# A change to a kernel

A Trainium2 kernel in raw Bass. Each change is traced through the code before it is run; then its result is given, and at the end why.

## The inputs

From the reference program:

~~~python
D_MODEL = 1024
BATCH = 1
SEQ = 512
DEPTH = 2
GRID_W = 64
CTX_LEN = 256
N_MIXERS = 4
F32 = jnp.float32
RMS_EPS = 1e-6
L2_EPS = 1e-6
ROPE_BASE = 10000.0
NA_HEADS = 16
NA_HEAD_DIM = D_MODEL // NA_HEADS
NA_WIN_ROWS = 8
NA_WIN_COLS = 16
GDN_HEADS = 8
GDN_HEAD_DIM = D_MODEL // GDN_HEADS
GDN_WIDTH = GDN_HEADS * GDN_HEAD_DIM
GDN_CONV = 3
GDN_CHUNK = 64
DIFF_HEADS = 8
DIFF_HEAD_DIM = D_MODEL // (2 * DIFF_HEADS)
DIFF_Q_BLOCK = 128
HY_ORDER = 2
HY_CONV = 3
HY_EMB_DIM = 33
HY_FILTER_WIDTH = 64
HY_MAX_DECAY = math.log(1e-2) / 0.3
HY_MIN_DECAY = math.log(1e-2) / 1.5
FFN_DIM = 2816
MOE_EXPERTS = 8
MOE_TOP_K = 2
MOE_FFN_DIM = 1408
kernel_name = 'hybrid_latent_diffusion_block'
~~~

The reference program's inputs, by name, type and shape:

~~~text
x: float32 [1, 512, 1024]
c: float32 [1, 1024]
ctx: float32 [1, 256, 1024]
c_ctx: float32 [1024]
ada_w: float32 [2, 1024, 6144]
ada_b: float32 [2, 6144]
norm_g: float32 [2, 2, 1024]
na_w_qkv: float32 [1024, 3072]
na_q_norm: float32 [64]
na_k_norm: float32 [64]
na_rpb: float32 [16, 15, 31]
na_w_o: float32 [1024, 1024]
gdn_w_qkv: float32 [1024, 3072]
gdn_conv: float32 [3, 3072]
gdn_w_gate: float32 [1024, 1024]
gdn_w_beta: float32 [2, 1024, 8]
gdn_w_decay: float32 [2, 1024, 8]
gdn_a_log: float32 [2, 8]
gdn_dt_bias: float32 [2, 8]
gdn_out_norm: float32 [128]
gdn_w_o: float32 [1024, 1024]
diff_w_qkv: float32 [1024, 3072]
diff_q_norm: float32 [64]
diff_k_norm: float32 [64]
diff_lambda: float32 [4, 64]
diff_out_norm: float32 [128]
diff_w_o: float32 [1024, 1024]
hy_w_in: float32 [1024, 3072]
hy_conv: float32 [3, 3072]
hy_filt_w1: float32 [33, 64]
hy_filt_b1: float32 [64]
hy_filt_freq: float32 [2, 64]
hy_filt_w2: float32 [64, 64]
hy_filt_b2: float32 [64]
hy_filt_w3: float32 [64, 4096]
hy_filt_b3: float32 [4096]
hy_skip: float32 [2, 1024]
hy_w_o: float32 [1024, 1024]
ffn_w_in: float32 [1, 1024, 5632]
ffn_w_out: float32 [1, 2816, 1024]
moe_router: float32 [1, 1024, 8]
moe_w_in: float32 [1, 8, 1024, 2816]
moe_w_out: float32 [1, 8, 1408, 1024]
~~~

## The kernel

This version passes the check below. Parts that the changes do not touch are left out, as marked.

~~~python
from contextlib import ExitStack
import numpy as np
import concourse.bass as bass
from concourse import mybir
F32 = mybir.dt.float32
U32 = mybir.dt.uint32
ALU = mybir.AluOpType
ACT = mybir.ActivationFunctionType
AX = mybir.AxisListType
P = 128
D = 1024
KD = D // P
CTX, LAT = 256, 512
TOK = CTX + LAT
GRID_R, GRID_C = 8, 64
BANK = 512
EPS = 1e-6
SLOT = 4096
SLOTS = 4
# ... lines 20 to 29 left out
WIN_SHIFT = (16, 8, 0)
# ... lines 31 to 36 left out
C_IDENT = 0
C_MEAN = C_IDENT + P
C_HALF = C_MEAN + P
C_ONES = C_HALF + P
# ... lines 41 to 54 left out
C_EPS = C_SLOT + 2 * P
# ... lines 56 to 58 left out
def constants():
    c = np.zeros((P, C_ALL), np.float32)
    i = np.arange(P)
    row, col = i[:, None], i[None, :]
# ... lines 63 to 67 left out
    for v, (block, start) in enumerate(((0, 0), (1, 8), (3, 32))):
# ... lines 69 to 93 left out
S_C = 0
S_ADAB = S_C + 2 * KD
# ... lines 96 to 138 left out
    m.ht = sb("hidden", KD * TOK)
    m.ring = sb("weight_ring", SLOTS * SLOT)
    m.work = sb("work", 19500)
    m.const = sb("constants", C_ALL)
    m.small = sb("small_inputs", S_ALL)
    m.mod = sb("modulation", 2 * 48 * 2)
    m.moda = sb("modulation_scale", 2 * 2 * KD * 2)
    m.sc = sb("silu_c", 2 * KD)[:, :]
    m.sc32 = sb("silu_c_wide", 32 * KD)[:, :].rearrange("p (k v) -> p k v", k=KD)
    m.psum = [ctx.enter_context(nc.psum_tensor(f"bank{i}", [P, BANK], F32)) for i in range(8)]
    m.X = m.xt[:, :].rearrange("p (k t) -> p k t", k=KD)
    m.H = m.ht[:, :].rearrange("p (k t) -> p k t", k=KD)
    m.MOD = m.mod[:, :].rearrange("p (l c k v) -> p l c k v", l=2, c=6, k=KD)
    m.MODA = m.moda[:, :].rearrange("p (l n k v) -> p l n k v", l=2, n=2, k=KD)
    return m
def cut(m, at, cols):
    return m.work[:, at:at + cols]
def const(m, at, cols=P):
    return m.const[:, at:at + cols]
def semaphores(m, phase, names):
    return [m.ctx.enter_context(m.nc.semaphore(f"{phase}_{n}")) for n in names.split()]
def slot(m, n):
    return m.ring[:, n * SLOT:(n + 1) * SLOT]
ADA_EARLY = BANK // P
# ... lines 163 to 166 left out
def load_and_modulation(m):
    nc, dram = m.nc, m.dram
    (small_in, turned, even_out, odd_out, silu_c, acc_ok, modulated, mod_sum, mod_scale) = semaphores(
        m, "in", "small_in turned even_out odd_out silu_c acc_ok modulated mod_sum mod_scale")
    tile_in = semaphores(m, "in", " ".join(f"tile_in{t}" for t in range(6)))
    slab_in = semaphores(m, "in", " ".join(f"slab_in{n}" for n in range(SLOTS + 1)))
    raw = cut(m, 0, 6 * D).rearrange("p (t d) -> p t d", t=6)
    sig = cut(m, 6 * D, 2 * KD)
    VEC_SLABS = (0, 2, 4)
    acc = cut(m, 6 * D + 2 * KD, len(VEC_SLABS) * 2 * BANK).rearrange("p (s v n) -> p s v n", s=len(VEC_SLABS), v=2)
    ident = const(m, C_IDENT)
    lat = dram["x"][0].rearrange("(r c) d -> c r d", c=GRID_C)
    adaw = dram["ada_w"].rearrange("l (k p) n -> l p k n", p=P)
# ... lines 180 to 183 left out
        def _(sp):
            sp.dma_start(m.small[:, :], dram["small"]).then_inc(small_in, 16)
            sp.dma_start(m.const[:, :], dram["const"]).then_inc(small_in, 16)
            for t in range(6):
                src = dram["ctx"][0, t * P:(t + 1) * P, :] if t < 2 else lat[16 * (t - 2):16 * (t - 1)]
                sp.dma_start(raw[:, t, :], src).then_inc(tile_in[t], 16)
            for s in range(SLOTS + 1):
                src = adaw[0][:, :, s * BANK:(s + 1) * BANK] if s < SLOTS else adaw[1][:, :, 0:BANK]
                sp.dma_start(slab(s), src).then_inc(slab_in[s], 16)
# ... lines 193 to 221 left out
        def _(act):
            act.wait_ge(small_in, 32)
            nc.scalar.activation(sig, m.small[:, S_C:S_C + 2 * KD], ACT.Sigmoid).then_inc(silu_c, 1)
            for n in range(1, 12, 2):
                act.wait_ge(turned, n + 1)
                nc.scalar.copy(m.X[:, 4:8, (n // 2) * P:(n // 2 + 1) * P],
                               m.psum[n % 6][:, :].rearrange("p (k t) -> p k t", k=4)).then_inc(odd_out, 1)
# ... lines 229 to 256 left out
def norm_modulate(m, name, layer, norm, first=0, ahead=None):
# ... lines 258 to 261 left out
    even_sq, odd_sq, summed, root, rstd_ok, scaled, hidden = m.norm_sems
# ... lines 263 to 271 left out
    with nc.Block() as block:
        if ahead:
            @block.sync
            def _(sp):
                ahead(sp)
        @block.gpsimd
        def _(pool):
            for k in range(0, KD, 2):
                if k >= SQ:
                    pool.wait_ge(summed, summed_0 + k - SQ + 1)
                nc.gpsimd.tensor_tensor(sq[:, k % SQ, first:TOK], m.X[:, k, first:TOK], m.X[:, k, first:TOK],
                                        ALU.mult).then_inc(even_sq, 1)
        @block.tensor
        def _(pe):
            for k in range(KD):
                pe.wait_ge((even_sq, odd_sq)[k % 2], (even_0, odd_0)[k % 2] + k // 2 + 1)
                for b, (t0, t1, _) in enumerate(parts):
                    mm = nc.tensor.matmul(m.psum[b][:, 0:t1 - t0], const(m, C_MEAN), sq[:, k % SQ, t0:t1],
                                          start=(k == 0), stop=(k == KD - 1))
                mm.then_inc(summed, 1)
        @block.scalar
        def _(act):
            for k in range(1, KD, 2):
                if k >= SQ:
                    act.wait_ge(summed, summed_0 + k - SQ + 1)
                nc.scalar.activation(sq[:, k % SQ, first:TOK], m.X[:, k, first:TOK], ACT.Square).then_inc(odd_sq, 1)
            act.wait_ge(summed, summed_0 + KD)
            for b, (t0, t1, _) in enumerate(parts):
                nc.scalar.activation(rstd[:, t0:t1], m.psum[b][:, 0:t1 - t0], ACT.Sqrt,
                                     bias=const(m, C_EPS, 1)).then_inc(root, 1)
            for k in range(KD):
                act.wait_ge(scaled, scaled_0 + k + 1)
                for t0, t1, v in parts:
                    nc.scalar.activation(m.H[:, k, t0:t1], norm_x[:, k, t0:t1], ACT.Identity, bias=m.MOD[:, layer, 3 * norm, k, v:v + 1],
                                         scale=m.MODA[:, layer, norm, k, v:v + 1]).then_inc(hidden, 1)
        @block.vector
        def _(dve):
            dve.wait_ge(root, root_0 + len(parts))
            nc.vector.reciprocal(rstd[:, first:TOK], rstd[:, first:TOK]).then_inc(rstd_ok, 1)
            dve.wait_ge(rstd_ok, rstd_0 + 1)
            for k in range(KD):
                nc.vector.tensor_tensor(norm_x[:, k, first:TOK], m.X[:, k, first:TOK], rstd[:, first:TOK],
                                        ALU.mult).then_inc(scaled, 1)
# ... lines 315 to 324 left out
        src = bass.AP(tensor=m.dram["bias"].tensor, offset=(pair * 2 + h) * (BIAS_DC * DR), ap=[[DR, 16], [1, 8], [1, BIAS_RUN]])
# ... lines 326 to 334 left out
def neighbourhood_attention(m, ahead):
# ... lines 336 to 338 left out
     mod_scale) = semaphores(
# ... lines 340 to 342 left out
    w_in, bias_in = m.na_w_in, m.na_bias_in
    ada_in = semaphores(m, "na", "ada_in0 ada_in1 ada_in2 ada_in3")
    at = [0]
# ... lines 346 to 358 left out
    S = area(4 * BANK).rearrange("p (s h n) -> p s h n", s=2, h=2)
# ... lines 360 to 363 left out
    adaw = dram["ada_w"].rearrange("l (k p) n -> l p k n", p=P)
# ... lines 365 to 369 left out
    BATCHES = ((0, 4), (4, 6))
    NORM = {3: 0, 5: 1}
    ADA_SLABS = 2
    ADA_STEP, ADA_SUM_STEP = 1, 2
    ada_steps = ring_steps(2 * ADA_SLABS, 4)
    ada_rows = m.ring[:, SLOT + 3 * KD * P + 4 * P:2 * SLOT]
    def ada_slab(s):
        return m.ring[:, 2 * SLOT + s * KD * WIN:2 * SLOT + (s + 1) * KD * WIN].rearrange("p (k n) -> p k n", k=KD)
    def raw(t):
        c = (t // 4) * SLOT + 3 * KD * P + (t % 4) * 2 * P
        return m.ring[:, c:c + 2 * P]
# ... lines 381 to 390 left out
    with nc.Block() as block:
        @block.sync
        def _(sp):
            def shift_v(u):
                sp.dma_start(vs[0:64, :, :], v[64:128, u, 2:5, :]).then_inc(shifted, 16)
                sp.dma_start(vs[64:128, :, :], v[0:64, u, 3:6, :]).then_inc(shifted, 16)
            sp.wait_ge(v_out, 6)
            shift_v(0)
            def body(i, u, pair, more):
                if more:
                    sp.wait_ge(bias_used, pair + 1)
                    load_attention_bias(m, sp, pair + 1)
                if not isinstance(i, int):
                    sp.wait_ge(projected, pair * 6 + 6)
                    load_attention_weights(m, sp, u, pair + 2)
                for j in range(ADA_SLABS):
                    s, _, _, before = ada_steps[u * ADA_SLABS + j]
                    sp.wait_ge(ada_used, i * (2 * ADA_SLABS) + before)
                    col = pair * (WIN * ADA_SLABS) + (2 * D + WIN * j)
                    sp.dma_start(ada_slab(s), adaw[0][:, :, bass.ds(col, WIN)]).then_inc(ada_in[s], 16)
                if not more:
                    sp.wait_ge(flipped, NA_PAIRS * 3)
                    sp.wait_ge(ada_summed, NA_PAIRS)
                    ahead(sp)
                if more:
                    sp.wait_ge(v_out, pair * 6 + 12)
                    sp.wait_ge(weighted, pair * N + 2 * N)
                    shift_v(1 - u)
            pairs(sp, body)
        @block.gpsimd
        def _(pool):
# ... lines 422 to 426 left out
            def bias(n, u):
                h, var = divmod(n, 3)
                src = table[:, h, :].rearrange("p (c r) -> p c r", r=DR)
                last = 47 - WIN_SHIFT[var]
# ... lines 431 to 444 left out
            def body(i, u, pair, more):
                if not more:
                    return
                for t in range(6):
                    square(t, pair + 1)
                    if t == 0:
                        pool.wait_ge(bias_in, pair * 32 + 64)
                    bias(t, 1 - u)
                pool.wait_ge(bias_ready, pair * 6 + 12)
                pool.sem_inc(bias_used, 1)
            pairs(pool, body)
        @block.tensor
        def _(pe):
# ... lines 458 to 512 left out
            def body(i, u, pair, more):
# ... lines 514 to 519 left out
                for n in range(N):
# ... lines 521 to 561 left out
                    if lat:
                        near, first = [(v[:, u], 2), (vs, 0), (vs, 1), (v[:, u], 4)][j]
# ... lines 564 to 573 left out
        def _(act):
            act.sem_inc(turned_out, 2)
            e64 = const(m, C_EPS + 1, 1)
            def take_raw(t, pair, u):
                act.wait_ge(projected, pair * 6 + (t + 1))
                nc.scalar.copy(raw(t), m.psum[6][:, 0:2 * P]).then_inc(raw_out, 1)
                nc.scalar.copy(v[:, u, t, :], m.psum[6][:, 2 * P:3 * P]).then_inc(v_out, 1)
            def take_root(batch, pair):
                t0, t1 = BATCHES[batch]
                act.wait_ge(summed, pair * 6 + t1)
                nc.scalar.activation(rstd[:, t0:t1], ss[:, t0:t1], ACT.Sqrt, bias=e64).then_inc(root, 1)
            def take_flipped(g, pair, u):
                act.wait_ge(flipped, pair * 3 + (g + 1))
                nc.scalar.activation(q[:, u, 2 * g * P:2 * (g + 1) * P], m.psum[7][:, 0:2 * P], ACT.Identity, scale=gain)
                nc.scalar.copy(k_[:, u, 2 * g * P:2 * (g + 1) * P], m.psum[7][:, 2 * P:4 * P]).then_inc(qk_ready, 1)
            def exp(n, pair):
                for h in range(2):
                    b = 4 * (2 * (n % 2) + h)
                    act.wait_ge(maxed, (pair * N + n) * 2 + h + 1)
                    nc.scalar.activation(S[:, n % 2, h, 0:cols(n)], S[:, n % 2, h, 0:cols(n)], ACT.Exp,
                                         bias=stats[:, b:b + 1], accum_out=stats[:, b + 2:b + 3]).then_inc(exped, 1)
# ... lines 595 to 602 left out
            def body(i, u, pair, more):
                for n in range(N):
# ... lines 605 to 616 left out
                    for h in range(2):
                        act.wait_ge(turned, (pair * N + n) * 2 + h + 1)
                        act.wait_ge(weighted, pair * N + n + N)
                        nc.scalar.copy(PT[:, h, 0:cols(n)], m.psum[2 + h][:, 0:cols(n)]).then_inc(turned_out, 1)
                    if n == ADA_STEP:
                        act.wait_ge(ada_used, i * (2 * ADA_SLABS) + (2 * ADA_SLABS + (u + 1) * ADA_SLABS))
                        nc.scalar.copy(ada_rows, m.psum[7][:, :]).then_inc(ada_out, 1)
# ... lines 624 to 630 left out
        def _(dve):
            dve.sem_inc(out_copied, 2)
            nc.vector.tensor_tensor(gain, m.small[:, S_QN:S_QN + 1], m.small[:, S_QN + 1:S_QN + 2], ALU.mult).then_inc(qk_gain, 1)
            dve.wait_ge(qk_gain, 1)
            nc.vector.tensor_scalar(gain, gain, float(NA_HD) ** 0.5, None, ALU.mult).then_inc(qk_gain, 1)
            def sums(t, pair):
                dve.wait_ge(squared, pair * 6 + (t + 1))
                nc.vector.tensor_reduce(ss[:, t], sq.rearrange("p (g n) -> p g n", g=4), AX.X, ALU.add).then_inc(summed, 1)
            def scale(batch, pair):
                t0, t1 = BATCHES[batch]
                dve.wait_ge(root, pair * 2 + (batch + 1))
                nc.vector.reciprocal(rstd[:, t0:t1], rstd[:, t0:t1]).then_inc(inv, 1)
# ... lines 643 to 647 left out
            def stage(n, pair, u):
# ... lines 649 to 653 left out
                for h in range(2):
                    dve.wait_ge(scored, (pair * N + n) * 2 + h + 1)
                    if j < 4:
                        nc.vector.tensor_tensor(S[:, n % 2, h, CTX:BANK], m.psum[h][:, CTX:BANK], bm[:, u, h, WIN_VARIANT[j], :],
                                                ALU.add).then_inc(biased, 1)
                    nc.vector.tensor_copy(S[:, n % 2, h, 0:CTX], m.psum[h][:, 0:CTX]).then_inc(staged, 1)
                for h in range(2):
# ... lines 661 to 664 left out
                    nc.vector.tensor_reduce(stats[:, b:b + 1], S[:, n % 2, h, 0:cols(n)], AX.X, ALU.max, negate=True).then_inc(maxed, 1)
# ... lines 666 to 679 left out
            def body(i, u, pair, more):
                for n in range(N):
# ... lines 682 to 697 left out
                    if n == 3:
                        dve.wait_ge(weighted, pair * N + FIRST_LAT + N)
                        dve.wait_ge(ada_summed, pair + 1)
                        nc.vector.tensor_copy(m.O[:, bass.ds(pair, 1), 0:CTX], m.psum[5][:, 0:CTX].unsqueeze(1))
                        groups, first = 2 * ADA_SLABS, 2 * KD
                        b = m.small[:, bass.ds(pair * groups + (S_ADAB + first), groups)].unsqueeze(2).broadcast_to([P, groups, 2])
                        nc.vector.tensor_tensor(
                            m.mod[:, bass.ds(pair * (2 * groups) + 2 * first, 2 * groups)].rearrange("p (g v) -> p g v", v=2),
                            m.psum[5][:, CTX:CTX + 2 * groups].rearrange("p (g v) -> p g v", v=2), b, ALU.add).then_inc(mod_sum, 1)
                        dve.wait_ge(mod_sum, pair + 1)
                        dve.sem_inc(out_copied, 1)
                    if more and n == 5:
                        scale(1, pair + 1)
                dve.wait_ge(weighted, pair * N + 2 * N)
                nc.vector.tensor_copy(m.O[:, bass.ds(pair, 1), CTX:TOK], m.psum[4][:, :].unsqueeze(1)).then_inc(out_copied, 1)
            pairs(dve, body)
            modulation_scale(m, 0, 1).then_inc(mod_scale, 1)
def ring_steps(n_slabs, n_slots):
    steps = []
    for j in range(n_slabs):
        same = [x for x in range(n_slabs) if x % n_slots == j % n_slots]
        at = same.index(j)
        before = n_slabs + same[at - 1] + 1 if at else same[-1] + 1
        steps.append((j % n_slots, len(same), at + 1, before))
    return steps
def projection_ahead(m, name, weight):
    m.w_o_in = semaphores(m, name, "w_in0 w_in1")
    w = weight.rearrange("(k p) n -> p k n", p=P)
    def ahead(sp):
        for s in range(2):
            sp.dma_start(slot(m, s).rearrange("p (k n) -> p k n", k=KD), w[:, :, s * BANK:(s + 1) * BANK]).then_inc(m.w_o_in[s], 16)
    return ahead
def project_to_residual(m, name, layer, first, load=None):
    nc = m.nc
    w_in = m.w_o_in
    product, added = semaphores(m, name, "product added")
    parts = [(CTX, TOK, 0)] + ([(0, CTX, 1)] if first == 0 else [])
    with nc.Block() as block:
        if load:
            @block.sync
            def _(sp):
                load(sp)
        @block.tensor
        def _(pe):
            for g in range(KD):
                pe.wait_ge(w_in[g // 4], 16)
                if g >= 4:
                    pe.wait_ge(added, (g - 3) * len(parts))
                ws = slot(m, g // 4).rearrange("p (k n) -> p k n", k=KD)
                for b, (t0, t1, _) in enumerate(parts):
                    for k in range(KD):
                        mm = nc.tensor.matmul(m.psum[2 * (g % 4) + b][:, 0:t1 - t0], ws[:, k, (g % 4) * P:(g % 4 + 1) * P],
                                              m.O[:, k, t0 - m.O_first:t1 - m.O_first], start=(k == 0), stop=(k == KD - 1))
                    mm.then_inc(product, 1)
        @block.vector
        def _(dve):
            for g in range(KD):
                for b, (t0, t1, v) in enumerate(parts):
                    dve.wait_ge(product, g * len(parts) + b + 1)
                    nc.vector.scalar_tensor_tensor(out=m.X[:, g, t0:t1], in0=m.psum[2 * (g % 4) + b][:, 0:t1 - t0],
                                                   scalar=m.MOD[:, layer, 2, g, v:v + 1], in1=m.X[:, g, t0:t1],
                                                   op0=ALU.mult, op1=ALU.add).then_inc(added, 1)
def swiglu_chunk(m, s):
    return slot(m, s)[:, 0:2 * KD * P].rearrange("p (s k n) -> p s k n", s=2, k=KD)
def load_swiglu_chunk(m, sp, c, column):
    wi = m.dram["ffn_w_in"][0].rearrange("(k p) (s n) -> p s k n", p=P, s=2)
    for ab in range(2):
        sp.dma_start(swiglu_chunk(m, c)[:, ab], wi[:, ab, :, column]).then_inc(m.ffn_w_in[c], 16)
def swiglu_ahead(m):
    m.ffn_w_in = semaphores(m, "ffn", "w_in0 w_in1")
    def ahead(sp):
        for c in range(2):
            load_swiglu_chunk(m, sp, c, slice(c * P, (c + 1) * P))
    return ahead
def swiglu(m):
# ... lines 773 to 898 stand in the diff
    back, = semaphores(m, "reorder", "back")
    tmp = cut(m, 0, KD * LAT).rearrange("p (k t) -> p k t", k=KD)
    with nc.Block() as block:
        @block.vector
        def _(dve):
            for k in range(KD):
                nc.vector.tensor_copy(tmp[:, k, :].rearrange("p (r c) -> p r c", c=GRID_C),
                                      m.X[:, k, CTX:TOK].rearrange("p (c r) -> p r c", r=GRID_R)).then_inc(copied, 1)
        @block.scalar
        def _(act):
            for k in range(KD):
                act.wait_ge(copied, k + 1)
                nc.scalar.copy(m.X[:, k, CTX:TOK], tmp[:, k, :]).then_inc(back, 1)
def experts(m):
    nc, dram = m.nc, m.dram
    EK = EFF // P
    SLABS = 6
    TURNS = 2 * EXPERTS
    HALF = 2 * P
    I32 = mybir.dt.int32
    w_in = semaphores(m, "moe", "w_in0 w_in1 w_in2 w_in3 w_in4 w_in5")
    out_in = semaphores(m, "moe", "out_in0 out_in1")
    gathered = semaphores(m, "moe", "gathered0 gathered1")
    scattered = semaphores(m, "moe", "scattered0 scattered1")
    (logits, logits_row, logits_turned, h_turned, h_even, h_odd, x_rows, rows_out, h_stored, rows_stored, gain_rows, gain_out, logits_ok, top,
     weights, route_exp, routed, ranked, rank_ok, table_ok, now_ok, built, picked, idx_ok, idx_kept, x_turned, x_out, product, silu_ok, gated,
     summed, sum_out, gate_ok, pool_go, ys_free) = semaphores(
        m, "moe", "logits logits_row logits_turned h_turned h_even h_odd x_rows rows_out h_stored rows_stored gain_rows gain_out logits_ok top "
                  "weights route_exp routed ranked rank_ok table_ok now_ok built picked idx_ok idx_kept x_turned x_out product silu_ok gated "
                  "summed sum_out gate_ok pool_go ys_free")
    at = [0]
    def area(cols):
        at[0] += cols
        assert at[0] <= 19500
        return cut(m, at[0] - cols, cols)
    IN = KD * BANK
    slab_4, slab_5 = area(IN), area(IN)
    HT = slab_4.rearrange("p (t d) -> p t d", t=4)
    RT = slab_5.rearrange("p (t d) -> p t d", t=4)
    XR = area(2 * D).rearrange("p (b d) -> p b d", b=2)
    XG = area(KD * HALF).rearrange("p (k s) -> p k s", k=KD)
    sa = area(2 * HALF).rearrange("p (u n) -> p u n", u=2)
    GT = area(EK * HALF).rearrange("p (k s) -> p k s", k=EK)
    SEL = area(4 * HALF).rearrange("p (t s) -> p t s", t=4)
    YS = area(2 * D).rearrange("p (b d) -> p b d", b=2)
    lg, top8 = (area(4 * 8).rearrange("p (t e) -> p t e", t=4) for _ in range(2))
    idx = area(4 * 8).bitcast(U32).rearrange("p (t e) -> p t e", t=4)
    chosen = area(5 * 8).rearrange("p (t e) -> p t e", t=5)
    eq = area(2 * 4 * 8).rearrange("p (w t e) -> p w t e", w=2, t=4)
    late, place = (area(4 * 8).rearrange("p (t e) -> p t e", t=4) for _ in range(2))
    small = area(4 * 4).rearrange("p (w t) -> p w t", w=4)
    table = area(3 * (TURNS + 1) * 4).rearrange("p (c e t) -> p c e t", c=3, e=TURNS + 1)
    count = area(EXPERTS + 1)
    county = area(EXPERTS + 1).bitcast(I32)
    now = area(3 * 4).rearrange("p (c t) -> p c t", c=3)
    row_next, row_now = (area(2).bitcast(I32) for _ in range(2))
    gate_next, gate_now = area(2), area(2)
    lrow = XR[:, 1, 0:LAT]
    out_pieces = (m.ht[:, 0:EK * BANK].rearrange("p (k n) -> p k n", k=EK), m.xt[:, 0:EK * BANK].rearrange("p (k n) -> p k n", k=EK))
    gain = (m.ht[:, EK * BANK:(EK + 1) * BANK], m.xt[:, EK * BANK:(EK + 1) * BANK])
    def in_slab(s):
        return (slab_4, slab_5)[s - SLOTS] if s >= SLOTS else slot(m, s)
    hidden = dram["hidden_rows"]
    wi = dram["moe_w_in"].rearrange("l e (k p) (s n) -> (l e) p s k n", p=P, s=2)
    wo = dram["moe_w_out"].rearrange("l e (k p) n -> (l e) p k n", p=P)
    ident = const(m, C_IDENT)
    B = m.psum
# ... lines 966 to 968 left out
    def rounds(eng, turn):
        eng.wait_ge(table_ok, 2)
        most = eng.value_load(county[0:1, EXPERTS:EXPERTS + 1], min_val=0, max_val=LAT)
        with eng.Fori(0, EXPERTS) as e:
            mine = eng.value_load(county[0:1, bass.ds(e, 1)], min_val=0, max_val=LAT)
# ... lines 974 to 977 left out
        with eng.If(most > HALF):
            with eng.Fori(EXPERTS, TURNS) as it:
                turn(it, 2)
    with nc.Block() as block:
        @block.sync
        def _(sp):
            def load_slab(e, j):
                n = width(j)
                dst = in_slab(j)[:, 0:KD * 2 * n].rearrange("p (s k n) -> p s k n", k=KD, s=2)
                for ab in range(2):
                    sp.dma_start(dst[:, ab], wi[bass.ds(e, 1), :, ab, :, j * HALF:j * HALF + n].rearrange("o p k n -> (o p) k n"))\
                        .then_inc(w_in[j], 16)
            def load_out(e, j):
                sp.dma_start(out_pieces[j], wo[bass.ds(e, 1), :, :, j * BANK:(j + 1) * BANK].rearrange("o p k n -> (o p) k n"))\
                    .then_inc(out_in[j], 16)
            def turn(it, e):
                for j in range(SLABS):
                    sp.wait_ge(product, it * EK + min(2 * j + 2, EK))
                    load_slab(e, j)
                for j in range(2):
                    sp.wait_ge(summed, it * 2 + j + 1)
# ... lines 999 to 1018 left out
        def _(pool):
            pool.sem_inc(ys_free, 1)
            def gather():
                for b in range(2):
                    nc.gpsimd.indirect_dma_start(out=XR[:, b, :], out_offset=None, in_=hidden,
                                                 in_offset=bass.IndirectOffsetOnAxis(ap=row_next[:, b:b + 1], axis=0)).then_inc(gathered[b], 16)
            def scatter(b):
                nc.gpsimd.indirect_dma_start(out=m.out[0], out_offset=bass.IndirectOffsetOnAxis(ap=row_now[:, b:b + 1], axis=0),
                                             in_=YS[:, b, :], in_offset=None, compute_op=ALU.add).then_inc(scattered[b], 16)
            def turn(it):
                pool.wait_ge(idx_ok, it + 2)
                pool.wait_ge(x_turned, it * 4 + 4)
                pool.sem_inc(pool_go, 1)
# ... lines 1032 to 1034 left out
                pool.sem_inc(pool_go, 1)
# ... lines 1036 to 1039 left out
                pool.sem_inc(ys_free, 1)
# ... lines 1041 to 1057 left out
        def _(pe):
            pe.sem_inc(product, EK)
            pe.sem_inc(summed, 2)
# ... lines 1061 to 1103 left out
            def turn(it, nb):
# ... lines 1105 to 1113 left out
                for c in range(EK):
                    if c % 2 == 0:
                        pe.wait_ge(w_in[c // 2], it * 32 + 32)
# ... lines 1117 to 1286 left out
class Steps:
    def __init__(self, sem, names):
        self.sem, self.names, self.next = sem, names, 0
# ... lines 1290 to 1298 left out
    def before(self, head, name):
# ... lines 1300 to 1302 left out
TILES = 6
# ... lines 1304 to 1317 left out
def delta_net(m):
    nc, dram = m.nc, m.dram
    w_in = m.gdn_w_in
    gate_in, pre_pe, pre_act, pre_dve = semaphores(m, "gdn", "gate_in pre_pe pre_act pre_dve")
    at = [0, SLOT]
# ... lines 1323 to 1340 left out
    S, DM = tiles(PROBLEMS, CH), tiles(PROBLEMS, CH)
# ... lines 1342 to 1361 left out
    small = m.small
    B = m.psum
# ... lines 1364 to 1382 left out
    SCAN, OUT = 4, 6
# ... lines 1384 to 1424 left out
    with nc.Block() as block:
        @block.sync
        def _(sp):
            def body(h, prep, scan):
                if prep and scan:
                    sp.wait_ge(pe_step, TE.before(h, "v"))
                    load_head_weights(m, sp, h)
                if scan:
                    sp.wait_ge(pe_scan_step, TS.before(h - 1, "gate"))
                    sp.dma_start(W[:, 3], wg[:, :, bass.ds((h - 1) * P, P)]).then_inc(gate_in, 16)
            turns(sp, body)
        @block.tensor
        def _(pe):
# ... lines 1438 to 1463 left out
            def body(h, prep, scan):
                first = not scan
# ... lines 1466 to 1695 left out
        def _(act):
# ... lines 1697 to 1715 left out
            def body(h, prep, scan):
# ... lines 1717 to 1805 left out
        def _(pool):
            pool.sem_inc(pool_step, GP.credit)
            def body(h, prep, scan):
# ... lines 1809 to 1861 left out
        def _(dve):
# ... lines 1863 to 1893 left out
            def body(h, prep, scan):
# ... lines 1895 to 1921 left out
                def value_rows(r):
                    n0 = 3 * r
                    t0 = n0 % TILES
# ... lines 1925 to 2045 left out
    for engine in (TE, SC, VE, GP, TS, SS, VS):
# ... lines 2047 to 2065 left out
def kernel(**inputs):
# ... lines 2067 to 2073 left out
    dram = {n: nc.dram_tensor(f"in_{n}", a.shape, mybir.dt.from_np(a.dtype), kind="ExternalInput").ap()
            for n, a in arrays.items()}
    out = nc.dram_tensor("out", (1, LAT, D), F32, kind="ExternalOutput").ap()
    dram["hidden_rows"] = nc.dram_tensor("hidden_rows", (LAT, D), F32, kind="Internal").ap()
# ... lines 2078 to 2080 left out
~~~

## The check

Each version is built for the chip and then run in the instruction-level simulator with its race detector on. The run must end, and the outputs must be finite and agree with the reference within bounds. A version can fail by a data race, a semaphore race, a deadlock, NaN or inf, wrong values, a read of memory that it has not written, or a refusal by the build. The simulator fills memory that was never written with NaN and refuses most reads of bytes that still belong to an earlier tile. The race detector takes semaphore waits and drains, with what follows from them, as order. Queue order serves between TensorE's matmuls and transposes, except in the row-tile case below; on another engine it does not order a compute instruction's write after an earlier compute instruction's read, whatever the distance. It also counts as data races, when nothing orders them, two engines on one PSUM bank and 32-partition quadrant, reads included; two matmuls from different row tiles of one tiling mode into one bank and quadrant; and two Pool instructions in which different Q7 cores both read or both write the same 16 partitions, the cores being counted from each operand's start partition. A wait on an engine's compute instruction covers its earlier compute instructions. Most reads of SBUF or PSUM bytes last written under another tensor's name are refused, padding included.

## Change 1, to the kernel above

~~~diff
--- before.py
+++ after.py
@@ -773,126 +773,313 @@
     nc, dram = m.nc, m.dram
     FK = FFN // P
     CHUNKS = 2
+    HT = TOK // 2
+    HK, HF = KD // 2, FK // 2
     w_in = m.ffn_w_in
     out_in = semaphores(m, "ffn", "out_in0 out_in1 out_in2 out_in3")
-    product, gated, silu_ok, out_product, added, acc_ok, mod_sum, mod_scale = semaphores(
-        m, "ffn", "product gated silu_ok out_product added acc_ok mod_sum mod_scale")
+    product, gated, silu_ok, added, acc_ok, mod_sum, mod_scale, copied, weights_ok, tokens_ok, late_ok, summed, ada_product = semaphores(
+        m, "ffn", "product gated silu_ok added acc_ok mod_sum mod_scale copied weights_ok tokens_ok late_ok summed ada_product")
     ada_in = semaphores(m, "ffn", "ada_in0 ada_in1")
     ADA = 2
     assert ADA_EARLY + ADA * FK == 48
     G = cut(m, 0, FK * TOK).rearrange("p (k t) -> p k t", k=FK)
-    sa = cut(m, FK * TOK, 2 * TOK).rearrange("p (s t) -> p s t", s=2)
-    acc = cut(m, (FK + 2) * TOK, 2 * ADA * P).rearrange("p (g v n) -> p g v n", g=ADA, v=2)
+    sa = cut(m, FK * TOK, TOK).rearrange("p (h t) -> p h t", h=2)
+    p1, p5, u2 = (cut(m, (FK + 1) * TOK + n * HT, HT) for n in range(3))
+    ada_rows = cut(m, (FK + 1) * TOK + 3 * HT, P)
+    up = m.ring[:, 2 * SLOT:4 * SLOT]
+    T1, T2, T4 = (up[:, n * HK * HT:(n + 1) * HK * HT].rearrange("p (k t) -> p k t", k=HK) for n in range(3))
+    T3 = m.H[:, 0:HK, HT:TOK]
+    ada_slabs = up[:, 3 * HK * HT:3 * HK * HT + 2 * KD * P].rearrange("p (g k n) -> p g k n", g=2, k=KD)
+    acc = up[:, 3 * HK * HT + 2 * KD * P:3 * HK * HT + 2 * KD * P + 2 * ADA * P].rearrange("p (g v n) -> p g v n", g=ADA, v=2)
     adaw = dram["ada_w"][1].rearrange("(k p) n -> p k n", p=P)
     wo = dram["ffn_w_out"][0].rearrange("(k p) n -> p k n", p=P)
-    def in_slab(s):
-        return swiglu_chunk(m, s)
-    def out_slab(s):
-        return slot(m, s)[:, 0:FK * P].rearrange("p (k n) -> p k n", k=FK)
-    def ada_slab(g):
-        return slot(m, 2 + g)[:, FK * P:(FK + KD) * P].rearrange("p (k n) -> p k n", k=KD)
+    B = m.psum
+    UP = ("P1", "P5", "P6", "P2", "P7", "P3", "P4")
+    CREDIT = 2 * len(UP)
+    def raw(c, ab, half):
+        return swiglu_chunk(m, c)[:, ab, half * HK:(half + 1) * HK, :]
+    def combined(c, n):
+        return slot(m, c)[:, 2 * KD * P + n * HK * P:2 * KD * P + (n + 1) * HK * P].rearrange("p (k n) -> p k n", k=HK)
+    def done(i, c, name):
+        return i * (CHUNKS * len(UP)) + (c * len(UP) + UP.index(name) + 1 + CREDIT)
+    OUT = ("P1", "P2", "P5", "P6", "P3", "P7", "P4")
+    PAIRS = KD // 2
+    QUARTER = HF * P
+    buffers = [m.ring[:, n * QUARTER:(n + 1) * QUARTER] for n in range(5)]
+    O_T = HF * HT
+    OT1 = m.ht[:, 0:O_T].rearrange("p (k t) -> p k t", k=HF)
+    OT2, OT4 = (m.ring[:, SLOTS * SLOT - n * O_T:SLOTS * SLOT - (n - 1) * O_T].rearrange("p (k t) -> p k t", k=HF) for n in (2, 1))
+    OT3 = G[:, 0:HF, HT:TOK]
+    buffers += [m.ht[:, O_T:O_T + QUARTER], cut(m, FK * TOK, QUARTER)]
+    buffers = [b.rearrange("p (k n) -> p k n", k=HF) for b in buffers]
+    buffer_in = list(out_in) + [w_in[0], w_in[1], ada_in[0]]
+    HELD = ((0, 1, 2, 3, 4), (5, 6, 4, 0, 1), (2, 3, 1, 5, 6), (4, 0, 6, 2, 3))
+    UP_DONE = CREDIT + FK * len(UP)
+    loads = {}
+    def out_done(r, name):
+        return UP_DONE + r * len(OUT) + OUT.index(name) + 1
+    def loaded(r, q):
+        n = HELD[r][q]
+        before = sum(HELD[x][y] == n for x in range(r) for y in range(4))
+        return buffer_in[n], (0 if n < 4 else 16 * FK) + 16 * (before + 1)
     with nc.Block() as block:
         @block.sync
         def _(sp):
             def body(i, c, first):
                 if not first:
-                    sp.wait_ge(gated, i * (2 * CHUNKS) + 2 * c + 2)
+                    sp.wait_ge(product, done(i - 1, c, "P4"))
                     load_swiglu_chunk(m, sp, c, bass.ds(i * (CHUNKS * P) + c * P, P))
                 for g in range(ADA):
                     sp.wait_ge(acc_ok, i * (CHUNKS * ADA * 2 * KD) + (c * ADA + g + 1) * 2 * KD)
-                    sp.dma_start(ada_slab(g), adaw[:, :, bass.ds(i * (CHUNKS * ADA * P) + (ADA_EARLY + c * ADA + g) * P, P)])\
+                    sp.dma_start(ada_slabs[:, g], adaw[:, :, bass.ds(i * (CHUNKS * ADA * P) + (ADA_EARLY + c * ADA + g) * P, P)])\
                         .then_inc(ada_in[g], 16)
             for c in range(CHUNKS):
                 body(0, c, True)
             with sp.Fori(1, FK // CHUNKS) as i:
                 for c in range(CHUNKS):
                     body(i, c, False)
-            for g in range(2):
-                sp.dma_start(out_slab(2 + g), wo[:, :, g * P:(g + 1) * P]).then_inc(out_in[g], 16)
-            for g in range(2, KD):
-                if g < 4:
-                    sp.wait_ge(gated, 2 * CHUNKS + 2 * (FK + g - 3))
+            def load_quarter(r, q):
+                k0, g = HF * (q % 2), r + PAIRS * (q // 2)
+                sem, _ = loaded(r, q)
+                sp.dma_start(buffers[HELD[r][q]], wo[:, k0:k0 + HF, g * P:(g + 1) * P]).then_inc(sem, 16)
+            last = FK // CHUNKS - 1
+            sp.wait_ge(product, done(last, 0, "P4"))
+            for q in range(2):
+                load_quarter(0, q)
+            sp.wait_ge(product, UP_DONE)
+            for q in range(2, 4):
+                load_quarter(0, q)
+            load_quarter(1, 0)
+            sp.wait_ge(gated, 2 * FK + 4)
+            load_quarter(1, 1)
+            for r in range(1, PAIRS):
+                sp.wait_ge(product, out_done(r - 1, "P6"))
+                for q in range(2, 4):
+                    load_quarter(r, q)
+                if r + 1 < PAIRS:
+                    sp.wait_ge(product, out_done(r - 1, "P4"))
+                    for q in range(2):
+                        load_quarter(r + 1, q)
+        @block.gpsimd
+        def _(pool):
+            def body(i, c):
+                a11, a12, a21, a22 = (raw(c, ab, half) for ab in range(2) for half in range(2))
+                s1, s2, s3, s4 = (combined(c, n) for n in range(4))
+                pool.wait_ge(w_in[c], i * 32 + 32)
+                pool.wait_ge(product, i * (CHUNKS * len(UP)) + (c + 1) * len(UP))
+                nc.gpsimd.tensor_tensor(s1, a21, a22, ALU.add).then_inc(weights_ok, 1)
+                pool.wait_ge(weights_ok, i * 8 + 4 * c + 1)
+                nc.gpsimd.tensor_tensor(s2, s1, a11, ALU.subtract).then_inc(weights_ok, 1)
+                nc.gpsimd.tensor_tensor(s3, a11, a21, ALU.subtract).then_inc(weights_ok, 1)
+                pool.wait_ge(weights_ok, i * 8 + 4 * c + 2)
+                nc.gpsimd.tensor_tensor(s4, a12, s2, ALU.subtract).then_inc(weights_ok, 1)
+            body(0, 0)
+            pool.wait_ge(tokens_ok, 1)
+            nc.gpsimd.tensor_tensor(T3, m.H[:, HK:KD, HT:TOK], T3, ALU.subtract).then_inc(late_ok, 1)
+            body(0, 1)
+            with pool.Fori(1, FK // CHUNKS) as i:
+                for c in range(CHUNKS):
+                    body(i, c)
+            for r in range(PAIRS):
+                a, b, c, d, e = (buffers[n] for n in HELD[r])
+                at = 4 * FK + 4 * r
+                for q in (2, 3, 0):
+                    pool.wait_ge(*loaded(r, q))
+                if r:
+                    pool.wait_ge(product, out_done(r - 1, "P3"))
                 else:
-                    sp.wait_ge(out_product, (g - 3) * 2)
-                sp.dma_start(out_slab((g + 2) % 4), wo[:, :, g * P:(g + 1) * P]).then_inc(out_in[g % 4], 16)
+                    pool.wait_ge(product, UP_DONE)
+                nc.gpsimd.tensor_tensor(e, c, d, ALU.add).then_inc(weights_ok, 1)
+                pool.wait_ge(weights_ok, at + 1)
+                nc.gpsimd.tensor_tensor(c, a, c, ALU.subtract).then_inc(weights_ok, 1)
+                pool.wait_ge(weights_ok, at + 2)
+                pool.wait_ge(product, out_done(r, "P1"))
+                nc.gpsimd.tensor_tensor(a, e, a, ALU.subtract).then_inc(weights_ok, 1)
+                pool.wait_ge(weights_ok, at + 3)
+                pool.wait_ge(*loaded(r, 1))
+                pool.wait_ge(product, out_done(r, "P2"))
+                nc.gpsimd.tensor_tensor(b, b, a, ALU.subtract).then_inc(weights_ok, 1)
         @block.tensor
         def _(pe):
-            pe.sem_inc(gated, 2 * CHUNKS)
+            pe.sem_inc(product, CREDIT)
+            pe.sem_inc(gated, 4)
+            pe.sem_inc(summed, 6)
+            pe.sem_inc(copied, 4)
+            pe.sem_inc(mod_sum, 1)
+            pe.sem_inc(ada_product, 2)
+            ones32 = const(m, C_ONES, 32)
             with pe.Fori(0, FK // CHUNKS) as i:
                 for c in range(CHUNKS):
+                    x, y, z = B[3 * c], B[3 * c + 1], B[3 * c + 2]
+                    def multiply(bank, w, t, first=True, last=True):
+                        for k in range(HK):
+                            mm = nc.tensor.matmul(bank[:, 0:HT], w[:, k, :], t[:, k, :], start=(first and k == 0), stop=(last and k == HK - 1),
+                                                  skip_group_check=True)
+                        mm.then_inc(product, 1)
+                    s1, s2, s3, s4 = (combined(c, n) for n in range(4))
                     pe.wait_ge(w_in[c], i * 32 + 32)
-                    pe.wait_ge(gated, i * (2 * CHUNKS) + 2 * c + 2)
-                    w, bank = in_slab(c), 4 * c
-                    for ab in range(2):
-                        for k in range(KD):
-                            mm = nc.tensor.matmul(m.psum[bank + ab][:, :], w[:, ab, k, :], m.H[:, k, CTX:TOK],
-                                                  start=(k == 0), stop=(k == KD - 1))
+                    pe.wait_ge(gated, i * 4 + 2 * c + 2)
+                    multiply(x, raw(c, 0, 0), m.H[:, 0:HK, 0:HT], last=False)
+                    pe.wait_ge(weights_ok, i * 8 + 4 * c + 1)
+                    pe.wait_ge(tokens_ok, 1)
+                    multiply(y, s1, T1, last=False)
+                    pe.wait_ge(weights_ok, i * 8 + 4 * c + 2)
+                    pe.wait_ge(tokens_ok, 2)
+                    pe.wait_ge(copied, i * 8 + 4 * c + 4 + 1)
+                    multiply(x, s2, T2, first=False, last=False)
+                    multiply(z, raw(c, 0, 1), m.H[:, HK:KD, 0:HT])
+                    pe.wait_ge(weights_ok, i * 8 + 4 * c + 3)
+                    pe.wait_ge(late_ok, 1)
+                    pe.wait_ge(copied, i * 8 + 4 * c + 4 + 3)
+                    multiply(x, s3, T3, first=False, last=False)
+                    pe.wait_ge(acc_ok, i * (CHUNKS * ADA * 2 * KD) + (c + 2) * ADA * 2 * KD)
+                    pe.wait_ge(copied, i * 8 + 4 * c + 4)
+                    for n in range(2 * ADA):
+                        mm = nc.tensor.matmul(B[6][32 * n:32 * n + 32, 0:P], ones32, acc[:, n // 2, n % 2, :], start=True, stop=True,
+                                              skip_group_check=True)
+                    mm.then_inc(ada_product, 1)
+                    pe.wait_ge(weights_ok, i * 8 + 4 * c + 4)
+                    multiply(y, s4, m.H[:, HK:KD, HT:TOK], first=False)
+                    pe.wait_ge(copied, i * 8 + 4 * c + 4 + 4)
+                    pe.wait_ge(mod_sum, i * 2 + c + 1)
+                    nc.tensor.matmul(B[7][:, 0:2 * ADA], ada_rows, const(m, C_IDENT)[:, 0:P:32], start=True, stop=True).then_inc(ada_product, 1)
+                    pe.wait_ge(tokens_ok, 3)
+                    pe.wait_ge(summed, i * 6 + 3 * c + 6 + 2)
+                    multiply(x, raw(c, 1, 1), T4, first=False)
+            for r in range(PAIRS):
+                a, b, c, d, e = (buffers[n] for n in HELD[r])
+                x, y, z = (B[3 * (r % 2) + n] for n in range(3))
+                first_add = len(OUT) * r
+                def multiply(bank, w, t, first=True, last=True):
+                    for k in range(HF):
+                        mm = nc.tensor.matmul(bank[:, 0:HT], w[:, k, :], t[:, k, :], start=(first and k == 0), stop=(last and k == HF - 1),
+                                              skip_group_check=True)
                     mm.then_inc(product, 1)
-                    for ab in range(2):
-                        for k in range(KD):
-                            mm = nc.tensor.matmul(m.psum[bank + 2 + ab][:, 0:CTX], w[:, ab, k, :], m.H[:, k, 0:CTX],
-                                                  start=(k == 0), stop=(k == KD - 1))
-                    pe.wait_ge(acc_ok, i * (CHUNKS * ADA * 2 * KD) + (c + 2) * ADA * 2 * KD)
-                    for g in range(ADA):
-                        for vec in range(2):
-                            at = CTX + 2 * g + vec
-                            mm = nc.tensor.matmul(m.psum[bank + 3][:, at:at + 1], acc[:, g, vec, :], const(m, C_ONES, 1), start=True, stop=True)
-                    mm.then_inc(product, 1)
-            for g in range(KD):
-                pe.wait_ge(out_in[g % 4], 16 * (g // 4 + 1))
-                if g < 4:
-                    pe.wait_ge(gated, 2 * FK + 2 * CHUNKS)
+                def read(name):
+                    return len(OUT) * r + OUT.index(name) + 1
+                pe.wait_ge(*loaded(r, 0))
+                if r < 2:
+                    pe.wait_ge(gated, 2 * FK + 2 + 2 * r)
                 else:
-                    pe.wait_ge(added, (g - 3) * 2)
-                for b, (t0, t1) in enumerate(((CTX, TOK), (0, CTX))):
-                    for k in range(FK):
-                        mm = nc.tensor.matmul(m.psum[2 * (g % 4) + b][:, 0:t1 - t0], out_slab((g + 2) % 4)[:, k, :], G[:, k, t0:t1],
-                                              start=(k == 0), stop=(k == FK - 1))
-                    mm.then_inc(out_product, 1)
+                    pe.wait_ge(added, len(OUT) * (r - 1))
+                multiply(x, a, G[:, 0:HF, 0:HT], last=False)
+                pe.wait_ge(*loaded(r, 1))
+                pe.wait_ge(gated, 2 * FK + 4)
+                multiply(z, b, G[:, HF:FK, 0:HT])
+                pe.wait_ge(tokens_ok, 4)
+                pe.wait_ge(weights_ok, 4 * FK + 4 * r + 1)
+                multiply(y, e, OT1, last=False)
+                pe.wait_ge(tokens_ok, 5)
+                pe.wait_ge(weights_ok, 4 * FK + 4 * r + 3)
+                pe.wait_ge(added, read("P1"))
+                multiply(x, a, OT2, first=False, last=False)
+                pe.wait_ge(weights_ok, 4 * FK + 4 * r + 4)
+                pe.wait_ge(added, read("P5"))
+                multiply(y, b, G[:, HF:FK, HT:TOK], first=False)
+                pe.wait_ge(tokens_ok, 7)
+                pe.wait_ge(weights_ok, 4 * FK + 4 * r + 2)
+                pe.wait_ge(added, read("P6"))
+                multiply(x, c, OT3, first=False)
+                pe.wait_ge(added, read("P2"))
+                multiply(z, d, OT4)
         @block.scalar
         def _(act):
             with act.Fori(0, FK // CHUNKS) as i:
                 for c in range(CHUNKS):
-                    act.wait_ge(gated, i * (2 * CHUNKS) + 2 * c + 2)
-                    for b, (t0, t1) in enumerate(((CTX, TOK), (0, CTX))):
-                        act.wait_ge(product, i * (2 * CHUNKS) + 2 * c + b + 1)
-                        nc.scalar.activation(sa[:, c, t0:t1], m.psum[4 * c + 2 * b][:, 0:t1 - t0], ACT.Silu).then_inc(silu_ok, 1)
+                    x, y = B[3 * c], B[3 * c + 1]
+                    act.wait_ge(product, done(i, c, "P1"))
+                    act.wait_ge(summed, i * 6 + 3 * c + 3 + 1)
+                    nc.scalar.copy(p1, x[:, 0:HT]).then_inc(copied, 1)
+                    act.wait_ge(product, done(i, c, "P5"))
+                    act.wait_ge(gated, i * 4 + 2 * c + 4)
+                    nc.scalar.copy(p5, y[:, 0:HT]).then_inc(copied, 1)
+                    act.wait_ge(product, done(i, c, "P6"))
+                    act.wait_ge(summed, i * 6 + 3 * c + 3 + 3)
+                    nc.scalar.copy(u2, x[:, 0:HT]).then_inc(copied, 1)
+                    act.wait_ge(summed, i * 6 + 3 * c + 6 + 1)
+                    nc.scalar.activation(sa[:, 0], sa[:, 0], ACT.Silu).then_inc(silu_ok, 1)
+                    act.wait_ge(ada_product, i * 4 + 2 * c + 3)
+                    nc.scalar.copy(ada_rows, B[6][:, 0:P]).then_inc(copied, 1)
+                    act.wait_ge(summed, i * 6 + 3 * c + 6 + 3)
+                    nc.scalar.activation(sa[:, 1], sa[:, 1], ACT.Silu).then_inc(silu_ok, 1)
         @block.vector
         def _(dve):
             dve.sem_inc(acc_ok, ADA * 2 * KD)
+            lo, hi = slice(0, HT), slice(HT, TOK)
+            nc.vector.tensor_tensor(T1, m.H[:, 0:HK, hi], m.H[:, 0:HK, lo], ALU.subtract).then_inc(tokens_ok, 1)
+            dve.wait_ge(tokens_ok, 1)
+            nc.vector.tensor_tensor(T2, m.H[:, HK:KD, hi], T1, ALU.subtract).then_inc(tokens_ok, 1)
+            dve.wait_ge(tokens_ok, 2)
+            nc.vector.tensor_tensor(T4, m.H[:, HK:KD, lo], T2, ALU.subtract).then_inc(tokens_ok, 1)
             with dve.Fori(0, FK // CHUNKS) as i:
                 for c in range(CHUNKS):
+                    x, y, z = B[3 * c], B[3 * c + 1], B[3 * c + 2]
+                    dve.wait_ge(ada_product, i * 4 + 2 * c + 1)
                     for g in range(ADA):
                         dve.wait_ge(ada_in[g], i * (16 * CHUNKS) + 16 * (c + 1))
                         for k in range(KD):
                             if k:
                                 dve.wait_ge(acc_ok, i * (CHUNKS * ADA * 2 * KD) + (((c + 1) * ADA + g) * KD + k) * 2)
                             for vec in range(2):
-                                out, x = acc[:, g, vec, :], m.sc[:, 2 * k + vec:2 * k + vec + 1]
+                                out, by = acc[:, g, vec, :], m.sc[:, 2 * k + vec:2 * k + vec + 1]
                                 if k == 0:
-                                    nc.vector.tensor_scalar(out, ada_slab(g)[:, k, :], x, None, ALU.mult).then_inc(acc_ok, 1)
+                                    nc.vector.tensor_scalar(out, ada_slabs[:, g, k, :], by, None, ALU.mult).then_inc(acc_ok, 1)
                                 else:
-                                    nc.vector.scalar_tensor_tensor(out=out, in0=ada_slab(g)[:, k, :], scalar=x, in1=out, op0=ALU.mult,
+                                    nc.vector.scalar_tensor_tensor(out=out, in0=ada_slabs[:, g, k, :], scalar=by, in1=out, op0=ALU.mult,
                                                                    op1=ALU.add).then_inc(acc_ok, 1)
-                    for b, (t0, t1) in enumerate(((CTX, TOK), (0, CTX))):
-                        dve.wait_ge(silu_ok, i * (2 * CHUNKS) + 2 * c + b + 1)
-                        if b:
-                            first = 48 + ADA_EARLY
-                            bias = m.small[:, bass.ds(i * (CHUNKS * ADA) + (S_ADAB + first + c * ADA), ADA)].unsqueeze(2).broadcast_to([P, ADA, 2])
-                            nc.vector.tensor_tensor(
-                                m.mod[:, bass.ds(i * (2 * CHUNKS * ADA) + 2 * (first + c * ADA), 2 * ADA)].rearrange("p (g v) -> p g v", v=2),
-                                m.psum[4 * c + 3][:, CTX:CTX + 2 * ADA].rearrange("p (g v) -> p g v", v=2), bias, ALU.add).then_inc(mod_sum, 1)
-                        nc.vector.tensor_tensor(G[:, bass.ds(i * CHUNKS + c, 1), t0:t1], sa[:, c, t0:t1].unsqueeze(1),
-                                                m.psum[4 * c + 2 * b + 1][:, 0:t1 - t0].unsqueeze(1), ALU.mult).then_inc(gated, 1)
-            dve.wait_ge(mod_sum, FK)
+                    dve.wait_ge(product, done(i, c, "P2"))
+                    dve.wait_ge(copied, i * 8 + 4 * c + 4 + 1)
+                    dve.wait_ge(gated, i * 4 + 2 * c + 4)
+                    nc.vector.tensor_tensor(sa[:, 0], p1, z[:, 0:HT], ALU.add).then_inc(summed, 1)
+                    dve.wait_ge(product, done(i, c, "P7"))
+                    dve.wait_ge(copied, i * 8 + 4 * c + 4 + 2)
+                    nc.vector.tensor_tensor(p5, p5, x[:, 0:HT], ALU.add).then_inc(summed, 1)
+                    dve.wait_ge(product, done(i, c, "P3"))
+                    dve.wait_ge(copied, i * 8 + 4 * c + 4 + 3)
+                    nc.vector.tensor_tensor(sa[:, 1], u2, y[:, 0:HT], ALU.add).then_inc(summed, 1)
+                    dve.wait_ge(silu_ok, i * 4 + 2 * c + 1)
+                    dve.wait_ge(product, done(i, c, "P4"))
+                    at = i * CHUNKS + c
+                    nc.vector.tensor_tensor(G[:, bass.ds(at, 1), lo], sa[:, 0:1], x[:, 0:HT].unsqueeze(1), ALU.mult).then_inc(gated, 1)
+                    dve.wait_ge(ada_product, i * 4 + 2 * c + 4)
+                    early = 48 + ADA_EARLY
+                    bias = m.small[:, bass.ds(i * (CHUNKS * ADA) + (S_ADAB + early + c * ADA), ADA)].unsqueeze(2).broadcast_to([P, ADA, 2])
+                    nc.vector.tensor_tensor(
+                        m.mod[:, bass.ds(i * (2 * CHUNKS * ADA) + 2 * (early + c * ADA), 2 * ADA)].rearrange("p (g v) -> p g v", v=2),
+                        B[7][:, 0:2 * ADA].rearrange("p (g v) -> p g v", v=2), bias, ALU.add).then_inc(mod_sum, 1)
+                    dve.wait_ge(silu_ok, i * 4 + 2 * c + 2)
+                    dve.wait_ge(summed, i * 6 + 3 * c + 6 + 2)
+                    nc.vector.tensor_tensor(G[:, bass.ds(at, 1), hi], sa[:, 1:2], p5.unsqueeze(1), ALU.mult).then_inc(gated, 1)
+            def add(r, name):
+                n = OUT.index(name)
+                x, y, z = (B[3 * (r % 2) + b] for b in range(3))
+                bank = {"P1": x, "P2": z, "P5": y, "P6": x, "P3": y, "P7": x, "P4": z}[name]
+                dve.wait_ge(product, out_done(r, name))
+                if len(OUT) * r + n:
+                    dve.wait_ge(added, len(OUT) * r + n)
+                for row, half in {"P1": ((0, 0),), "P2": ((0, 0),), "P5": ((1, 1),), "P6": ((0, 1),), "P3": ((0, 1),),
+                                  "P7": ((1, 1), (1, 0)), "P4": ((1, 0),)}[name]:
+                    g = r + PAIRS * row
+                    for t0, t1, v in (((0, CTX, 1), (CTX, HT, 0)) if half == 0 else ((HT, TOK, 0),)):
+                        op = nc.vector.scalar_tensor_tensor(out=m.X[:, g, t0:t1], in0=bank[:, t0 - half * HT:t1 - half * HT],
+                                                            scalar=m.MOD[:, 0, 5, g, v:v + 1], in1=m.X[:, g, t0:t1], op0=ALU.mult, op1=ALU.add)
+                op.then_inc(added, 1)
+            dve.wait_ge(product, UP_DONE)
+            dve.wait_ge(gated, 2 * FK + 4)
+            nc.vector.tensor_tensor(OT1, G[:, 0:HF, hi], G[:, 0:HF, lo], ALU.subtract).then_inc(tokens_ok, 1)
+            dve.wait_ge(tokens_ok, 4)
+            nc.vector.tensor_tensor(OT2, G[:, HF:FK, hi], OT1, ALU.subtract).then_inc(tokens_ok, 1)
+            add(0, "P1")
+            dve.wait_ge(tokens_ok, 5)
+            nc.vector.tensor_tensor(OT4, G[:, HF:FK, lo], OT2, ALU.subtract).then_inc(tokens_ok, 1)
+            add(0, "P2")
+            nc.vector.tensor_tensor(OT3, G[:, HF:FK, hi], OT3, ALU.subtract).then_inc(tokens_ok, 1)
+            dve.wait_ge(mod_sum, FK + 1)
             for norm in range(2):
                 modulation_scale(m, 1, norm).then_inc(mod_scale, 1)
-            for g in range(KD):
-                for b, (t0, t1) in enumerate(((CTX, TOK), (0, CTX))):
-                    dve.wait_ge(out_product, 2 * g + b + 1)
-                    nc.vector.scalar_tensor_tensor(out=m.X[:, g, t0:t1], in0=m.psum[2 * (g % 4) + b][:, 0:t1 - t0],
-                                                   scalar=m.MOD[:, 0, 5, g, b:b + 1], in1=m.X[:, g, t0:t1],
-                                                   op0=ALU.mult, op1=ALU.add).then_inc(added, 1)
+            for r in range(PAIRS):
+                for name in OUT[2 if r == 0 else 0:]:
+                    add(r, name)
 def reorder(m):
     nc = m.nc
     copied, = semaphores(m, "reorder", "copied")
~~~

### Trace

1. Hunks in order.
 - Set-up: HT=384, HK=4, HF=11. `sa` shrinks to 768 columns; `p1`, `p5`, `u2` and `ada_rows` lie in work. T1, T2, T4, `ada_slabs` and `acc` lie in ring slots 2-3, and T3 in H. `OT1`..`OT4`, seven quarter buffers, `HELD` and `OUT` are new, with new semaphores.
 - sync: chunk loads wait on `product`; output weights arrive as quarters.
 - gpsimd: new block forming sums of weights, in both phases.
 - tensor: seven products per chunk and per output pair, banks 0-5; modulation in banks 6 and 7.
 - scalar: copies p1, p5, u2, ada_rows, two Silus.
 - vector: token combinations, sums, G, the `add` chain into X.

2. Space. Work: 16896+768=17664, then 3*384 gives 18816, +128 = 18944, under 19500. Upper ring: 3*1536+2048+512=7168 of 8192. Slot: 2048+4*512=4096. Ring quarters end at 5*1408=7040; OT2 is 7936..12160, OT4 12160..16384. Buffer 5 is ht 4224..5632 of 6144; OT1 is ht 0..4224. Nothing overflows or overlaps there.

3. Algebra, up phase. s1=A21+A22, s2=s1-A11, s3=A11-A21, s4=A12-s2; T1=B12-B11, T2=B22-T1, T3=B22-B12, T4=B21-T2. Bank x holds P1, then +P6 (`u2`), then +P7, then +P4 with positive sign since T4 is negated. `sa[:,0]`=P1+P2 is gate lo; `sa[:,1]`=u2+P5+P3 is gate hi; `p5`+x is up hi; final x is up lo. Right. `start` is true only at P1, P5 and P2, one per bank, so no group's flags are cleared by another.

4. Up-phase counts. CREDIT=14; `done(0,0,"P1")`=15, `done(5,1,"P4")`=70+14+14=98, `done(10,1,"P4")`=168=UP_DONE=14+154. PE issues P1,P5,P6,P2,P7,P3,P4, as in `UP`. Pool's `i*14+(c+1)*7` equals `done(i-1,c,"P4")`, so combined(c) is free. PE holds P6 for the p1 copy (`copied` +1), P7 for u2 (+3), P4 for the sum reading x (`summed` +2). P3 writes y after p5's copy, which +3 covers. `gated` at (i,c): 4i+2c+2 is the credit of 4 plus every gated increment through (i-1,c). All agree.

5. Is a same-engine rewrite unordered there? p1 waits `summed` 6i+3c+4, the previous body's first sum; at (0,1) that is 7=6+1. p5 waits `gated` 4i+2c+4; u2 waits the third sum. DVE rewrites sa after `gated` 4i+2c+4. acc's first write waits `ada_product` 4i+2c+1, and PE had waited for all acc steps. Pool rewrites s1 through `product`, after PE waited weights_ok +4. Closed.

6. Modulation. Four matmuls write B[6] partitions 32n..32n+31, separate quadrants with K=128 throughout, so no two row tiles. ACT copies all 128 partitions, and the second matmul against `ident[:, 0:P:32]` picks rows 0,32,64,96 as (g,v) columns 0..3. B[7] is reused after `mod_sum` i*2+c+1, credit 1. Sound.

7. Deadlock? PE's last wait before P4 is `summed` +2, needing P7 and p5's copy, both earlier. Its `copied` +4 needs ACT past the first Silu, which needs P2 and the first sum. DVE's acc work needs only `ada_in`, whose DMA needs the previous acc. No cycle.

8. Algebra, output phase. Pool: e=c+d (S1), c=a-c (S3), a=e-a (S2), b=b-a (S4). PE: P1, P2, P5, P6 with a, P3 with b, P7 with c, P4 with d, matching `OUT`. `add` places P1 and P2 in (0,0), P5 in (1,1), x after P6 and y after P3 in (0,1), x after P7 in (1,1) and (1,0), z in (1,0). Right. Tokens 4,5,6,7 are OT1,OT2,OT4,OT3; OT3's in-place write follows `tokens_ok` 4. `loaded` bases: 352=11*32=22*16 for w_in and ada_in[0]. Right.

9. First quarter loads. Buffers 0,1 lie in slot 0, after `done(10,0,"P4")`=161. Buffers 2,3,5 wait UP_DONE. Buffer 6 (work 16896..18304, over sa, p1, part of p5) waits `gated` 48, DVE's last read of them. Closed.

10. Are later loads ordered after every reader? For r=1, sync does `sp.wait_ge(product, out_done(r - 1, "P6"))` = 168+4=172, then loads q=2 and q=3 into HELD[1][2]=4 and HELD[1][3]=0.
 - Buffer 4 is e of r=0. Readers: PE P5 (171) and Pool's third op `a, e, a`. PE waits weights_ok 88+3 before P6, so both precede 172. Closed.
 - Buffer 0 is a of r=0. PE reads it in P1 and P6, both done at 172. Pool reads it again in its fourth op, `nc.gpsimd.tensor_tensor(b, b, a, ALU.subtract)`, which increments weights_ok to 92.

11. What orders that fourth read before the DMA into buffer 0? PE's wait for 92, `pe.wait_ge(weights_ok, 4 * FK + 4 * r + 4)`, stands after P6's multiply and before P3 (173). P6 waits only for `tokens_ok` 5, weights_ok 91 and `added` for P1. That `added` step comes from DVE, which waits on P1 and tokens, not on Pool's fourth op. Sync never waits on weights_ok. The fourth op starts from weights_ok 91, loaded(0,1) and P2, so it and P6 are concurrent. At 172 the load of `buffers[0]` can be issued while Pool reads it. Nothing orders the pair.

12. Does it repeat? r=2 waits P6 of r=1 and loads HELD[2][3]=5, the a of r=1, and r=3 loads HELD[3][3]=2, the a of r=2. The same gap each time. Loads under `out_done(r - 1, "P4")` are ordered, since P3's wait for +4 comes first.

13. Does timing hide it? Pool's subtraction of 1408 elements probably ends before P6's eleven matmuls, so values would likely be right. A detector going by semaphore waits still sees a DMA write to ring 0..1408 with no path from Pool's read.

14. Weighing: space, algebra, counts, banks and flags hold. The single fault is the write of the round before's `a` (buffer 0 at r=1) against Pool's read of it, unordered on every schedule. The forecast is a data race in the output phase at r=1.

Verdict before the run: it fails with a data race (chance of passing: 5 in 100).

### Result

The version failed with a data race.

~~~text
RaceCondition: Single-core race (core 0)
WRITE(weight_ring) without proper synchronization with prior op READ(weight_ring) which is Pool instruction #204, but this WRITE is only synchronized with Pool instructions through #203. The current op is SDMA packets on HWDGE queue of SP (qSPDynamicHW) engines 0,1,2,3,4,5,6,7,8,9,10,11,12,13,14,15 (#182 on engine 0).
Prior Instruction I-3821 :  PL TensorTensor wait:S[ffn_product]>=170 out=[dt.float32@weight_ring_set+1408:[[16384, 128], [1, 1408]]] in=[dt.float32@weight_ring_set+1408:[[16384, 128], [1, 1408]], dt.float32@weight_ring_set:[[16384, 128], [1, 1408]]] op=AluOpType.subtract  update:S[ffn_weights_ok]++1
Current Instruction I-3732 :  SP DMACopy out=[dt.float32@weight_ring_set:[[16384, 128], [128, 11], [1, 128]]] in=[dt.float32@in_ffn_w_out_set+1442432:[[1024, 128], [131072, 11], [1, 128]]] queue=qSPDynamicHW mode=Copy oob_is_err=True cce_op=AluOpType.bypass single_packet=False ant_dge_precooked=True  update:S[ffn_out_in0]+=16
~~~

## Trying a fix

Steps 10 to 12 found it: Pool #204 is the fourth op, reading `weight_ring` from column 0; SP's `ffn_out_in0` DMA overwrites it knowing only #203. The load needs `weights_ok` at `4 * FK + 4 * r`, 92 for r=1; one wait also covers buffers 5 and 2.

~~~diff
--- before.py
+++ after.py
@@ -855,4 +855,5 @@
             for r in range(1, PAIRS):
                 sp.wait_ge(product, out_done(r - 1, "P6"))
+                sp.wait_ge(weights_ok, 4 * FK + 4 * r)
                 for q in range(2, 4):
                     load_quarter(r, q)
~~~

The counts 92, 96 and 100 are each reached by the fourth op of round r-1, so every overwrite of that round's `a` follows Pool's last read. That op needs only Pool's earlier ops, its own quarters, issued earlier, and P2, so no cycle forms. Pool's next increment waits for these loads, so the count cannot race. Bank reuse, token areas and the other buffers recount cleanly; a hidden fault in later rounds or in the values is the remaining risk. Chance of passing: 91 in 100.

The patched version passed the check.

The run confirms that waiting for `weights_ok` at 92, 96 and 100 removes the race and that no other fault shows; the patched version was not run on a chip. The patch cures the fault. It gives up the overlap of quarter 2's load with Pool's fourth operation, which only quarter 3 needs.

## Why change 1 failed

The rule comes from the check's description: only waits and drains, with what follows from them, order a DMA write after another engine's read. A count from PE vouches for Pool's reads only as far as PE's waits, with what follows from them, had covered them.

Before the change, only PE read the output slabs, so sync's wait `sp.wait_ge(out_product, (g - 3) * 2)` covered every reader. The change made Pool a second reader of the reused memory.

The Trainium skill's architecture page calls unsynchronised concurrent access to the same memory a real hazard. A chip could therefore subtract new weights in the failing version. How often that would happen is not known (not run), but nothing in that version's code prevents it.

The trace in hindsight. The forecast before the run was right, with the right cause. Steps 10 and 11 decided it, and the recounted numbers agree: `UP_DONE` 14+154=168, P5 171, P6 172, P3 173, `weights_ok` 91 and 92. Step 12 also holds: `HELD[2][3]`=5 and `HELD[3][3]`=2 are the `a` of the pairs before. One sentence of step 7 is false: DVE's acc work does not need only `ada_in`, since each body also waits for `ada_product` i*4+2c+1, as step 5 says. The credit covers the first body's count and the body before supplies each later one, so the conclusion of no cycle stands. Step 13's guess about timing and values is not run. The patched version passed with one more wait in sync, which settles for the simulator the doubts on space, algebra, counts and deadlock in steps 2 to 9. The recurrences of step 12 are removed as well, since the new wait stands in the loop over r.

To carry over. When buffers are rotated by a count from one engine, list every reader of each reused buffer, helper engines included, and check that this exact count comes after a wait on the last read, or that the overwriting engine also waits for that read itself, as the patch does. The next product may be the first to imply it.
